# A change to a kernel

A Trainium2 kernel in Tile. Each change is traced through the code before it is run; then its result is given, and at the end why.

## The inputs

From the reference program:

~~~python
D_MODEL = 2048
BATCH = 1
SEQ = 256
DEPTH = 1
HEAD_DIM = 128
N_HEADS_A = 6
N_HEADS_B = 6
N_HEADS_C = 4
W_A = N_HEADS_A * HEAD_DIM
W_B = N_HEADS_B * HEAD_DIM
W_C = N_HEADS_C * HEAD_DIM
Q_RANK_A = 512
KV_RANK_A = 256
N_IDX_HEADS = 16
IDX_DIM = 64
TOPK_A_MAX = 256
MOBA_BLOCK = 256
MOBA_TOPK = 3
N_MEM = 256
N_ALIBI = N_HEADS_A + N_HEADS_B
N_GROUPS = 4
EXPERTS_PER_GROUP = 8
N_EXPERTS = N_GROUPS * EXPERTS_PER_GROUP
TOPK_IN_GROUP = 2
D_EXPERT = 512
Q_BLOCK = 128
ALPHA = (2 * DEPTH) ** 0.25
BETA = (8 * DEPTH) ** -0.25
NORM_EPS = 1e-5
NEG = -1e30
kernel_name = 'hybrid_dsa_moba_mem_hmoe_deepnorm'
~~~

The reference program's inputs, by name, type and shape:

~~~text
x: float32 [1, 256, 2048]
mem: float32 [1, 256, 2048]
w_mem_kv: float32 [2048, 1024]
w_in: float32 [1, 2048, 3664]
g_cq: float32 [1, 512]
g_ckv: float32 [1, 256]
g_kidx: float32 [1, 64]
b_kidx: float32 [1, 64]
w_uq: float32 [1, 512, 768]
w_uqi: float32 [1, 512, 1024]
w_ukv: float32 [1, 256, 1536]
w_up_a: float32 [1, 768, 2048]
w_up_b: float32 [1, 768, 2048]
w_up_c: float32 [1, 512, 2048]
w_gate: float32 [1, 2048, 6144]
b_gate: float32 [1, 6144]
w_o: float32 [1, 2048, 2048]
ln1_g: float32 [1, 2048]
ln1_b: float32 [1, 2048]
w_grp: float32 [1, 2048, 4]
b_grp: float32 [1, 4]
w_rt: float32 [1, 2048, 32]
b_rt: float32 [1, 32]
w1: float32 [1, 32, 2048, 512]
w3: float32 [1, 32, 2048, 512]
w2: float32 [1, 32, 512, 2048]
ln2_g: float32 [1, 2048]
ln2_b: float32 [1, 2048]
~~~

## The kernel

This version passes the check below. Parts that the changes do not touch are left out, as marked.

~~~python
from contextlib import ExitStack
import concourse.bass as bass
import concourse.tile as tile
from concourse import mybir
from concourse.masks import make_identity
from concourse._compat import with_exitstack
F32 = mybir.dt.float32
F32R = mybir.dt.float32r
BF16 = mybir.dt.bfloat16
I32 = mybir.dt.int32
U32 = mybir.dt.uint32
AF = mybir.ActivationFunctionType
ALU = mybir.AluOpType
AX = mybir.AxisListType
PSUM = bass.MemoryType.PSUM
P = 128
D = 2048
T = 256
NKT = D // P
HD = 128
HA, HB, HC = 6, 6, 4
NIH, IDIM = 16, 64
NM = 256
TOPK = T // 4
NG, EPG = 4, 8
NE = NG * EPG
DE = 512
SLOT = 32
NQ = NE // 4
ALPHA = 2.0 ** 0.25
EPS = 1e-5
BIG = 1e30
ISC = HD ** -0.5
SLOPES = [2.0 ** (-8.0 * i / (HA + HB)) for i in range(1, HA + HB + 1)]
W2D = 2 * D
NSK = 3
HALVES = 8, 11, 15
NW, NL = 36, 40
PRE = 2 * (NSK + 1)
WOL = (3, 8, 13, 18, 23, 28, 34, 41)
XL = (1, 10, 20, 30, 39)
KW = (6, 6)
SP, LATE = 3, 3
@with_exitstack
def hybrid_trunk(ctx: ExitStack, tc: tile.TileContext, xp, xT, memT, w_mem_kv, w_in, gq, gkv, g_kidx, b_kidx,
# ... lines 46 to 48 left out
    cst = ctx.enter_context(tc.tile_pool(name="cst", bufs=1))
    keep = ctx.enter_context(tc.tile_pool(name="keep", bufs=1))
    ident = cst.tile([P, P], F32, name="ident")
    make_identity(nc, ident)
    io = cst.tile([P, SLOT + 1], F32, name="io")
    nc.gpsimd.iota(io, pattern=[[1, SLOT + 1]], base=0, channel_multiplier=0, allow_small_or_imprecise_dtypes=True)
    io32, io1 = io[:, :SLOT], io[:, 1:]
    tri = cst.tile([P, P], BF16, name="tri")
    ones = cst.tile([P, P], BF16, name="ones")
    nc.vector.memset(ones, 1.0)
    nhalf = cst.tile([P, 1], F32, name="nhalf")
    nc.vector.memset(nhalf, -0.5)
    wb = ctx.enter_context(tc.tile_pool(name="wb", bufs=1))
    stt = wb.tile([P, 6 * 512], F32, name="stt")
    ph1 = ExitStack()
    cs1 = ph1.enter_context(tc.tile_pool(name="cs1", bufs=1))
    gq_s = cs1.tile([P, 4], F32, name="gq_s")
    gkv_s = cs1.tile([P, 2], F32, name="gkv_s")
    bg_s = cs1.tile([P, 48], F32, name="bg_s")
    g1p = cst.tile([P, NKT], F32, name="g1p")
    b1p = cst.tile([P, NKT], F32, name="b1p")
    g1n = cst.tile([P, NKT], F32, name="g1n")
    b1n = cst.tile([P, NKT], F32, name="b1n")
    wgr = cs1.tile([P, NKT, NW], F32, name="wgr")
    gw_s, bw_s = (cst.tile([P, NW], F32, name=n) for n in ("gw_s", "bw_s"))
    red = cs1.tile([P, 2, NW], F32, name="red")
    onf = cs1.tile([P, 1], F32, name="onf")
    def load_consts():
        nc.sync.dma_start(gq_s, gq)
        nc.sync.dma_start(gkv_s, gkv)
        nc.sync.dma_start(gki, g_kidx.partition_broadcast(P))
        nc.sync.dma_start(bki, b_kidx.partition_broadcast(P))
        nc.sync.dma_start(bg_s, bg)
        nc.sync.dma_start(g1p, ln1_gp)
        nc.sync.dma_start(b1p, ln1_bp)
        for t, r in ((g1n, 0), (b1n, 8)):
            nc.sync.dma_start(t.rearrange("p (c j) -> p c j", c=2),
                              ln_rows[r:r + 8, :].rearrange("(c a) (b j) -> (a b) c j", c=2, j=8))
    def rsqrt_eps(pool, dst, src, scale, tag):
        t = pool.tile([P, 1], F32, name=f"re_{tag}", tag="re")
        nc.vector.tensor_scalar(t, src, scale, EPS, ALU.mult, ALU.add)
        nc.gpsimd.tensor_tensor(dst, t, nhalf, ALU.pow)
    xm = ph1.enter_context(tc.tile_pool(name="xm", bufs=4))
    wsp = ph1.enter_context(tc.tile_pool(name="wsp", bufs=3))
    wks = ExitStack()
    wk = wks.enter_context(tc.tile_pool(name="wk", bufs=2))
    k2 = ctx.enter_context(tc.tile_pool(name="k2", bufs=1, side="right"))
    slots = [k2.tile([P, W2D], F32, name=f"wk{i}") for i in range(NSK)]
    mos = ExitStack()
    g8 = mos.enter_context(tc.tile_pool(name="g8", bufs=6, side="right"))
    mo = mos.enter_context(tc.tile_pool(name="mo", bufs=4, side="right"))
    ps1 = ExitStack()
    pj = ps1.enter_context(tc.tile_pool(name="pj", bufs=4, space=PSUM))
    pa = ps1.enter_context(tc.tile_pool(name="pa", bufs=3, space=PSUM))
    class Ring:
        def __init__(self, t, o, n, w):
            self.v, self.i = [t[:, o + k * w:o + (k + 1) * w] for k in range(n)], -1
        def __call__(self):
            self.i += 1
            return self.v[self.i % len(self.v)]
# ... lines 109 to 115 left out
        def __init__(self, H, L, per):
            self.Ht, self.Lt, self.per = H, L, per
        def H(self, kt, a=0, b=T):
            return self.Ht[kt // self.per][:, kt % self.per, a:b]
        def L(self, kt, a=0, b=T):
            return self.Lt[kt // self.per][:, kt % self.per, a:b]
    def split(h, l, src):
        nc.scalar.copy(h, src)
        nc.vector.tensor_tensor(l, src, h.bitcast(F32), ALU.subtract)
    def act_tiles(pool, nm):
        ts = [pool.tile([P, 8, T], F32R, name=f"{nm}{n}", tag="a") for n in ("H0", "L0", "H1", "L1")]
        return Act(ts[0::2], ts[1::2], 8)
    stg = Ring(stt, 0, 6, 512)
    def load_part(a, src, kt, n, nm, st=None):
        if st is None:
            st = stg()[:, :n * T].rearrange("p (k t) -> p k t", t=T)
        nc.sync.dma_start(st, src[:, kt:kt + n, :])
        o = kt % 8
        split(a.Ht[kt // 8][:, o:o + n, :], a.Lt[kt // 8][:, o:o + n, :], st)
    units = []
    R = {}
    def proj(src, c0, n, act, nkt, kind, evac, last=False):
# ... lines 138 to 140 left out
        for u in range(nu):
            def ld(u=u):
                st = state["s", u] = stg()
                R["ld"] = nc.sync.dma_start(st[:, :kp * n].rearrange("p (k n) -> p k n", k=kp),
                                  src[u * kp * P:(u + 1) * kp * P, c0:c0 + n].rearrange("(k p) n -> p k n", p=P))
            def sp(u=u):
                wh, wl = (wsp.tile([P, 512], F32R, name=t, tag=t) for t in ("wh", "wl"))
                split(wh[:, :kp * n], wl[:, :kp * n], state.pop(("s", u))[:, :kp * n])
                state[u] = (wh, wl)
            def mm(u=u, cs=(0, 1)):
                if u == 0:
                    state["ps"] = [pj.tile([P, 512], F32, name=f"ps{h}", tag="ps") for h in range(2 if kind == "S" or n > 256 else 1)]
# ... lines 153 to 173 left out
            def run(u=u):
                mm(u, (0,) if last and u >= nu - 3 else (0, 1))
                if u < nu - 1:
                    return
                if not last:
                    return evac(state["ps"])
                evac(state["ps"], (0,))
                mm(u - 2, (1,))
                mm(u - 1, (1,))
                logit_step(len(WO) - 1, 0)
                mm(u, (1,))
                R["fin"] = state["ps"][1]
            units.append((ld, sp, run))
    def proj_cols(src, c0, ncols, act, nkt, kind, evac):
        for o in range(0, ncols, 512):
            n = min(512, ncols - o)
            proj(src, c0 + o, n, act, nkt, kind, lambda ps, o=o, n=n: evac(ps, o, n))
    A = {}
    A["x"] = act_tiles(xm, "x")
    xst = [mo.tile([P, 8, T], F32, name=f"xst{i}", tag="a") for i in range(2)]
    X = lambda: A["x"]
    cqL = g8.tile([P, 8, T], F32R, name="cqL", tag="g")
    ckL = g8.tile([P, 8, T], F32R, name="ckL", tag="g")
# ... lines 197 to 199 left out
    wi = wk.tile([P, 2, NIH], F32, name="wi", bufs=1)
    later = []
    def latent(ps, c, n, a, gs, nm):
        sq = t512()
        ss = wk.tile([P, 1], F32, name=f"ss_{nm}", tag="ss")
        nc.scalar.activation(sq[:, :n], ps, AF.Square, accum_out=ss)
        rs = wk.tile([P, 1], F32, name=f"rs_{nm}", tag="rs")
# ... lines 207 to 209 left out
        def rest():
            tp = pa.tile([P, 4, P], F32, name=f"tp_{nm}", tag="pa")
            kn = n // P
            for k in range(kn):
                nc.tensor.transpose(tp[:, k, :], cn[:, k * P:(k + 1) * P], ident)
            cg = t512().rearrange("p (k t) -> p k t", t=P)
            nc.vector.tensor_tensor(cg[:, :kn], tp[:, :kn], gs.unsqueeze(2).to_broadcast([P, kn, P]), ALU.mult)
            split(a.Ht[0][:, 0:kn, c * P:(c + 1) * P], a.Lt[0][:, 0:kn, c * P:(c + 1) * P], cg[:, :kn])
        later.append((10, rest))
    def ev_cq(ps):
        for c in range(2):
            latent(ps[c], c, 512, A["cq"], gq_s, f"cq{c}")
    def ev_ckv(ps):
        for c in range(2):
            st = wk.tile([P, 6], F32, name=f"kst{c}", tag="kst")
            mv = wk.tile([P, 2], F32, name=f"kmv{c}", tag="kmv")
            nc.vector.bn_stats(st, ps[c][:, 256:320])
            nc.vector.bn_aggr(mv, st)
            rs = wk.tile([P, 1], F32, name=f"krs{c}", tag="rs")
# ... lines 229 to 235 left out
            def rest(c=c, kc=kc):
                tp = pa.tile([P, 512], F32, name=f"ktp{c}", tag="pa")
                nc.tensor.transpose(tp[:, :P], kc.rearrange("p a b -> p (a b)"), ident)
                nc.scalar.copy(kiT[:, c * P:(c + 1) * P], tp[:, :P])
# ... lines 240 to 243 left out
    mkv = g8.tile([P, 8, T], F32, name="mkv", tag="g")
    mk = mkv[:, 0:4]
    mv_ = mkv[:, 4:8].rearrange("p (c a) b -> p c (a b)", c=2)
    def blk_evac(dst, scale=None):
        def ev(ps, o, n):
            for b in range(0, n // P, 2):
                d = dst(o // P + b)
                s = ps[b // 2].rearrange("p (k t) -> p k t", k=2)
                if (b // 2) % 2 == 0:
                    nc.scalar.mul(d, s, 1.0 if scale is None else scale)
                else:
                    nc.vector.tensor_scalar(d, s, 1.0 if scale is None else scale, None, ALU.mult)
        return ev
    def tok_evac(dst):
        def ev(ps, o, n):
            nc.scalar.copy(dst[:, 0, o:o + n], ps[0][:, :n])
            nc.vector.tensor_copy(dst[:, 1, o:o + n], ps[1][:, :n])
        return ev
    qct = g8.tile([P, 8, T], F32, name="qct", tag="g")
    proj_cols(w_in, 3152, 512, X, NKT, "W", blk_evac(lambda b: qct[:, b:b + 2], ISC))
    M = lambda: A["m"]
    proj(w_mem_kv, 0, 512, M, NKT, "W", lambda ps: blk_evac(lambda b: mk[:, b:b + 2])(ps, 0, 512))
    proj(w_mem_kv, 512, 512, M, NKT, "S", lambda ps: tok_evac(mv_)(ps, 0, 512))
    slots.append(keep.tile([P, W2D], F32, name="wkk"))
    qa, ka = (slots[3][:, h * D:(h + 1) * D].rearrange("p (k t) -> p k t", t=T) for h in range(2))
    va = va_[:, 0:6].rearrange("p (c a) b -> p c (a b)", c=2)
    CQ, CKV = (lambda: A["cq"]), (lambda: A["ckv"])
# ... lines 271 to 275 left out
    qb = g8.tile([P, 8, T], F32, name="qb", tag="g")
    kb = g8.tile([P, 8, T], F32, name="kb", tag="g")
# ... lines 278 to 284 left out
    def mk_vb():
        t = g8.tile([P, 8, T], F32, name="vb", tag="g")
        vbt["v"] = t[:, 0:6].rearrange("p (c a) b -> p c (a b)", c=2)
# ... lines 288 to 292 left out
    def gate_evac(ps, o, n, late):
        t = gt[o // 1024]
        for b in range(n // P):
            blk = o // P + b
            nc.scalar.activation(t[:, blk % 8, :], ps[b // 2][:, b % 2 * T:b % 2 * T + T], AF.Sigmoid if late else AF.Identity,
                                 bias=bg_s[:, blk:blk + 1])
    def gate_sigmoid(k, b):
        t = gt[k][:, 2 * b:2 * b + 2].rearrange("p k t -> p (k t)")
        nc.scalar.activation(t, t, AF.Sigmoid)
    GO = [0, 2, 4, 1, 3, 5]
# ... lines 303 to 306 left out
    O = {}
    mg = {}
    class OAct:
        def __init__(self, b0):
            self.b0 = b0
        def H(self, kt, a=0, b=T):
            return O["a"].H(self.b0 + kt, a, b)
        def L(self, kt, a=0, b=T):
            return O["a"].L(self.b0 + kt, a, b)
    def up_evac(br, s):
        def gslice(b):
            return gt[b * 2 + s // 2][:, (s % 2) * 4:(s % 2) * 4 + 4, :]
        def ev(ps):
            g = gslice(br)
            for h in range(2):
                nc.vector.tensor_tensor(g[:, 2 * h:2 * h + 2], ps[h].rearrange("p (k t) -> p k t", t=T),
                                        g[:, 2 * h:2 * h + 2], ALU.mult)
            if br:
                g0 = gslice(0)
                nc.vector.tensor_tensor(g0, g0, g, ALU.add)
                if br == 2:
                    m = mg["a"]
                    o = (s % 2) * 4
                    split(m.Ht[s // 2][:, o:o + 4, :], m.Lt[s // 2][:, o:o + 4, :], g0)
# ... lines 331 to 335 left out
    WO = [(0, 512, 0), (512, 512, 4), (1024, 512, 8), (1536, 256, 12), (1792, 256, 14)]
    def load_x(i):
        o, w, kt = WO[i]
        for c in range(2):
            nc.sync.dma_start(x1p[c][:, kt:kt + w // P], xp[c * P:(c + 1) * P, kt:kt + w // P, :])
    def wo_evac(i):
        _, w, kt = WO[i]
        nj = w // P
        def ev(ps, cs=(0, 1)):
            if i + 1 == len(WO):
                for _ in last_steps(0, ps[0]):
                    pass
                return
            for c in cs:
                residual_sum(i, c, ps[c])
            for c in cs:
                for k in range(kt, kt + nj, 2):
                    row_stats(c, k)
            for c in cs:
                later.append((2, lambda c=c: logit_step(i, c)))
        return ev
    V = tc.keep_in_program_order
    def residual_sum(i, c, ps):
        _, w, kt = WO[i]
        nj = w // P
        a = x1p[c][:, kt:kt + nj]
        return nc.vector.scalar_tensor_tensor(a, a, ALPHA, ps[:, :w].rearrange("t (p j) -> t j p", j=nj),
                                              ALU.mult, ALU.add)
    def row_stats(c, k):
        return nc.vector.bn_stats(R["st"][:, c, k // 2, :], x1p[c][:, k:k + 2].rearrange("t j p -> t (j p)"))
    def last_steps(c, ps):
        V(residual_sum(len(WO) - 1, c, ps))
        yield
        V(row_stats(c, NKT - 2))
        yield
        V(nc.vector.bn_aggr(mv1[:, c], R["st"][:, c]))
        yield
        V(nc.vector.tensor_scalar(re1[:, c:c + 1], mv1[:, c, 1:2], 1.0, EPS, ALU.mult, ALU.add))
        V(nc.gpsimd.tensor_tensor(rs1[:, c:c + 1], re1[:, c:c + 1], nhalf, ALU.pow))
        yield
        V(nc.vector.tensor_scalar(nm1[:, c:c + 1], mv1[:, c, 0:1], -1.0, None, ALU.mult))
        yield
    def logit_step(i, c):
        o, w, kt = WO[i]
        nj = w // P
        if i == 0 and c == 0:
            R["lg"] = pa.tile([P, 2, 256], F32, name="lg", tag="lg", bufs=1)
        lg = R["lg"]
        tp = pa.tile([P, 4, P], F32, name=f"xt{c}{i}", tag="pa")
# ... lines 385 to 391 left out
    for i, (o, w, _) in enumerate(WO):
        proj(w_o, o, w, lambda: mg["a"], NKT, "S", wo_evac(i), last=i == len(WO) - 1)
    n7 = len(units)
    def idx_steps(c):
        if True:
            ws = P * (c + 1)
            sc = scs[c]
            for hp in range(0, 8, 2):
                pts = [pa.tile([P, 2, T], F32, name=f"ip{c}{hp}{j}", tag="pa") for j in range(2)]
# ... lines 401 to 412 left out
            m8 = wk.tile([P, 8], F32, name=f"m8{c}", tag="m8")
# ... lines 414 to 422 left out
    def head(nm, q, k, v, ob, bias, slope):
        pT = pTr().rearrange("p (k t) -> p k t", t=T)
        for c in range(2):
            ws = T if bias is None else P * (c + 1)
            sp = pa.tile([P, 512], F32, name=f"sp{nm}{c}", tag="pa")
# ... lines 428 to 433 left out
            nm_ = wk.tile([P, 1], F32, name=f"mx{nm}{c}", tag="mx")
            nc.vector.tensor_reduce(nm_, s[:, :ws], AX.X, ALU.max, negate=True)
            p = sr() if bias is None else s
            sm = wk.tile([P, 1], F32, name=f"sm{nm}{c}", tag="sm")
            nc.scalar.activation(p[:, :ws], s[:, :ws], AF.Exp, bias=nm_, accum_out=sm)
            rc = wk.tile([P, 1], F32, name=f"rc{nm}{c}", tag="rc")
# ... lines 440 to 442 left out
            tp = pa.tile([P, 2, P], F32, name=f"pp{nm}{c}", tag="pa")
# ... lines 444 to 448 left out
        op = pa.tile([P, 512], F32, name=f"op{nm}", tag="pa")
# ... lines 450 to 456 left out
    def hsl(h):
        return slice(h * HD, (h + 1) * HD)
    def attn_A(h):
        return head(f"a{h}", qa[:, h, :], ka[:, h, :], lambda sc, h=h: va[:, sc, hsl(h)], h,
                            lambda c: R[f"da{c}"], SLOPES[2 * h])
    def attn_C(h):
        return head(f"c{h}", qct[:, h, :], mk[:, h, :], lambda sc, h=h: mv_[:, sc, hsl(h)], HA + HB + h,
                            None, None)
    def attn_B(h):
        return head(f"b{h}", qb[:, h, :], kb[:, h, :], lambda sc, h=h: vbt["v"][:, sc, hsl(h)], HA + h,
                            lambda c: dist[c], SLOPES[2 * h + 1])
# ... lines 468 to 470 left out
    def step():
        k = 0
        while k < min(2, len(fill)):
            try:
                next(fill[k])
                k += 1
            except StopIteration:
                fill.pop(k)
    def emit(lo, hi, filler=False):
        for i in range(lo, hi):
            for k, lead in ((0, 5), (1, 2)):
# ... lines 482 to 497 left out
    def keep_warm(n, tag="pa"):
        t = pa.tile([P, P], F32, name="warm", tag=tag, bufs=1 if tag == "lg" else 3)
        for _ in range(n):
            nc.tensor.matmul(t, ones, ones, start=True, stop=True)
    def load_m(q):
        if q == 0:
            A["m"] = act_tiles(mo, "m")
        load_part(A["m"], memT, 2 * q, 2, "m")
    def routers():
# ... lines 507 to 519 left out
        def sums():
            ps = pa.tile([P, 2, NW], F32, name="psr", tag="pa")
            nc.tensor.matmul(ps, onf.to_broadcast([P, P]), red, start=True, stop=True)
            nc.vector.tensor_copy(gw_s, ps[:, 0, :])
            nc.vector.tensor_tensor(bw_s, ps[:, 1, :], bw_s, ALU.add)
        later.append((6, sums))
    LAST = [(0, 1024), (1024, 512), (1536, 512)]
    class Stream:
        def __init__(self, first):
# ... lines 529 to 540 left out
            else:
                self.jobs = [(k, None) for k in u]
        def add(self, ts, once=False):
            self.free += [(t, None) for t in ts]
            if once:
                self.once |= {id(t) for t in ts}
        def ready(self):
            k, h = self.jobs[self.i]
            if k in self.slot:
                old = self.slot[k][1]
            else:
                if k[0] == "n":
                    self.free = [f for f in self.free if f[0] is not self.ln]
                if not self.free:
                    return False
                old = self.free[0][1]
            return old is None or (old, 1 if h is None else h) in self.done
        def load(self):
            if R.get("ld") is None:
                return self.load_now()
            with tc.issue_after(R["ld"].ins):
                self.load_now()
        def load_now(self):
# ... lines 564 to 581 left out
            nc.sync.dma_start(t[:, sl], src[:, sl])
        def need(self, key):
            while key not in self.slot or any(j[0] == key for j in self.jobs[self.i:self.i + 8]):
                self.load()
            return self.slot[key][0]
        def used(self, keys, h=1):
            for k in keys:
                t = self.slot[k][0]
                if (k, 0) not in self.done and id(t) not in self.once:
                    self.free.append((t, k))
                self.done |= {(k, 0), (k, h)}
            while self.i < len(self.jobs) and self.ready():
                self.load()
    main = Stream(True)
# ... lines 596 to 607 left out
    fill.extend([idx_steps(0), idx_steps(1)] + [attn_A(h) for h in range(HA)] + [attn_C(h) for h in range(HC)])
    emit(n3, n4, True)
    fill.extend([attn_B(h) for h in range(HB)])
    gu = (n5 - n4) // 6
    for n, i in enumerate(GO):
        gt[i] = g8.tile([P, 8, T], F32, name=f"g{i}", tag="g")
        for k in range(gu):
            emit(n4 + n * gu + k, n4 + n * gu + k + 1, True)
            if n == LATE and k % 2 and k // 2 < 4 * LATE:
                gate_sigmoid(GO[k // 8], k // 2 % 4)
            if n >= LATE and k % 8 == 4 and main.i < PRE:
                main.load()
            if n == 4 and k == 4:
                routers()
        if n == LATE - 1:
# ... lines 623 to 629 left out
    g16 = ctx.enter_context(tc.tile_pool(name="g16", bufs=1, side="right", reuse_waits="tile"))
    slots += [g16.tile([P, W2D], F32, name=f"wg{i}") for i in range(4)]
    wx = g16.tile([P, W2D], F32, name="wx")
    x1n = [[stt[:, o:o + 1024].rearrange("t (k p) -> t k p", p=P) for o in v] for v in ((0, 1024), (2048,))]
    x1p = [wx[:, c * D:(c + 1) * D].rearrange("t (k p) -> t k p", p=P) for c in range(2)]
    w2k = ph1.enter_context(tc.tile_pool(name="w2k", bufs=2, reuse_waits="tile"))
    cs2 = ctx.enter_context(tc.tile_pool(name="cs2", bufs=1, side="right", reuse_waits="tile"))
    mv1 = cs2.tile([P, 2, 2], F32, name="mv1")
    rs1, nm1, re1, nb1 = (cs2.tile([P, 2], F32, name=n) for n in ("rs1", "nm1", "re1", "nb1"))
    lgt = cs2.tile([P, 2, NL], F32, name="lgt")
    nc.vector.memset(lgt, -3e38)
    R["xs"] = w2k.tile([P, 4, P], F32, name="xs", bufs=1)
    R["st"] = w2k.tile([P, 2, 8, 6], F32, name="st1", bufs=1)
    main.ln = slots[-1]
    main.add(slots[NSK + 1:])
    for i in range(n6, n7):
        emit(i, i + 1)
        k = i - n6
        if k in XL:
            with tc.issue_after(R["ld"].ins):
                load_x(XL.index(k))
        if k in WOL:
            main.load()
    gl, el = lgt[:, :, NE:], lgt[:, :, :NE]
    gv, ev = (cs2.tile([P, 2, 8], F32, name=n) for n in ("gv", "ev"))
    gi = ei = cs2.tile([P, 2, 8], U32, name="ei")
    gne = cs2.tile([P, 2, NG], F32, name="gne")
    def normalise(c, s, eng):
# ... lines 658 to 664 left out
        for v, d in vd:
            if eng == "a":
                V(nc.scalar.activation(d, v, AF.Identity, scale=rs1[:, c:c + 1], bias=nb1[:, c:c + 1]))
            else:
                V(nc.gpsimd.tensor_scalar(d, v, rs1[:, c:c + 1], nb1[:, c:c + 1], ALU.mult, ALU.add))
    def route_steps(c):
        v = nc.vector
# ... lines 672 to 696 left out
        ms = [(tri, 0, c), (tri, 1, c)] + ([(ones, 0, 0), (ones, 1, 0)] if c else [])
        for n, (m, k, b) in enumerate(ms):
            nc.tensor.matmul(pp[:, c], m, o2[:, b, k], start=(n == 0), stop=(n == len(ms) - 1))
        yield
        V(v.tensor_tensor(o12[:, c], o2[:, c, 0], o2[:, c, 1], ALU.add))
# ... lines 702 to 707 left out
    pp = pa.tile([P, 2, NE], F32, name="pos", tag="pa")
# ... lines 709 to 711 left out
    keep_warm(KW[0])
    logit_step(len(WO) - 1, 1)
    for k in "ababab":
        next(steps[k])
    ph1.close()
    accp = ctx.enter_context(tc.tile_pool(name="accp", bufs=1, reuse_waits="tile"))
    acc2, yb2 = (accp.tile([P, W2D], F32, name=n) for n in ("acc", "yb"))
    main.add([acc2, yb2], True)
    rt = ctx.enter_context(tc.tile_pool(name="rt", bufs=1, reuse_waits="tile"))
    ew = ctx.enter_context(tc.tile_pool(name="ew", bufs=2, reuse_waits="tile"))
    xgp = ctx.enter_context(tc.tile_pool(name="xgp", bufs=1, reuse_waits="tile"))
    x1n[1].append(xgp.tile([P, 8, P], F32, name="x1n"))
    xg = xgp.tile([P, NKT, P], F32, name="xg")
    rows = rt.tile([32, 256], F32, name="rows")
    R["ld"] = None
    acc = [acc2[:, c * D:(c + 1) * D] for c in range(2)]
    yb, hb, tmp = (yb2[:, a:b] for a, b in ((0, D), (D, D + DE), (D + 2 * DE, D + 3 * DE)))
    hT = yb2[:, D + DE:D + 2 * DE].rearrange("p (k t) -> p k t", k=4)
    main.load()
    main.load()
    nc.sync.dma_start(rows, ln_rows)
    PS = {}
    def psum2():
        ps1.close()
        for n, b in (("py", 4), ("phh", 1), ("pm", 1)):
            PS[n] = ctx.enter_context(tc.tile_pool(name=n, bufs=b, space=PSUM, reuse_waits="tile"))
    o2 = rt.tile([P, 2, 2, NE], BF16, name="o2")
    o12 = rt.tile([P, 2, NE], BF16, name="o12")
    posm1 = rt.tile([P, 2, NE], F32, name="posm1")
    S0 = rt.tile([P, 2, 4, SLOT], F32, name="S0")
# ... lines 742 to 744 left out
    for k in "caca":
        next(steps[k])
    main.add([wx])
    main.load()
    comb = rt.tile([P, 2, NE], F32, name="comb")
    ez = rt.tile([P, 2, NL], F32, name="ez")
    gs = rt.tile([P, 2], F32, name="gs")
    es = rt.tile([P, 2], F32, name="es")
    def weights():
        for sl, m in ((slice(NE, NL), gv), (slice(0, NE), ev)):
            n = sl.stop - sl.start
            nc.vector.tensor_tensor(ez[:, :, sl], lgt[:, :, sl], m[:, :, 0:1].to_broadcast([P, 2, n]), ALU.subtract)
        nc.scalar.activation(ez, ez, AF.Exp)
        nc.vector.tensor_reduce(gs, ez[:, :, NE:], AX.X, ALU.add)
# ... lines 759 to 763 left out
        pc = pa.tile([P, 512], F32, name="cnt", tag="lg", bufs=1)
        nc.tensor.matmul(pc[:, :NE], ones, o12[:, 0], start=True, stop=False)
        nc.tensor.matmul(pc[:, :NE], ones, o12[:, 1], start=False, stop=True)
        nc.vector.tensor_reduce(mxc, pc[:, :NE], AX.X, ALU.max)
        nc.vector.tensor_scalar(thr[:, :7], io1[:, :7], float(SLOT), mxc, ALU.mult, ALU.is_lt)
        nc.vector.tensor_reduce(nrf, thr[:, :7], AX.X, ALU.add)
        nc.vector.tensor_copy(nri, nrf)
    mxc = rt.tile([P, 1], F32, name="mxc")
    thr = rt.tile([P, 8], F32, name="thr")
    nrf = rt.tile([P, 1], F32, name="nrf")
    nri = rt.tile([P, 1], I32, name="nri")
    st2 = rt.tile([P, 2, 4, 6], F32, name="st2")
    def row_bcast(ps, r):
        for k in range(2):
            nc.tensor.matmul(ps[:, k * 256:(k + 1) * 256], ident[0:32, r + k:r + k + 1].to_broadcast([32, P]), rows,
                             start=True, stop=True)
    def residual(s):
        gb, bb = (PS["py"].tile([P, 512], F32, name=f"{n}{s}", tag="yp") for n in ("gb", "bb"))
        row_bcast(gb, 2 * s)
        row_bcast(bb, 8 + 2 * s)
        for c in range(2):
            a = acc[c][:, s * 512:(s + 1) * 512]
            nc.vector.tensor_tensor(tmp.rearrange("t (p j) -> t j p", j=8),
                                    x1n[c][s // 2][:, :, 64 * (s % 2):64 * (s % 2) + 64],
                                    gb.rearrange("t (p j) -> t j p", j=8), ALU.mult)
            nc.vector.tensor_tensor(tmp, tmp, bb, ALU.add)
            nc.vector.scalar_tensor_tensor(a, tmp, ALPHA, a, ALU.mult, ALU.add)
    def stats2(c, o, w):
        for k in range(o // 512, (o + w) // 512):
            nc.vector.bn_stats(st2[:, c, k, :], acc[c][:, k * 512:(k + 1) * 512])
    def moe_round(ws, first):
        def select(q):
            nc.vector.tensor_tensor(S0, posm1[:, :, 4 * q:4 * q + 4].unsqueeze(3).to_broadcast([P, 2, 4, SLOT]),
                                    io1.unsqueeze(1).unsqueeze(1).to_broadcast([P, 2, 4, SLOT]), ALU.is_equal)
            return S0
        def gather(S, k4, gp, c, pin=lambda i: i):
            for j in range(4):
                pin(nc.tensor.matmul(gp[:, j, :], x1n[c][k4 // 2][:, 4 * (k4 % 2) + j, :], S[:, c].rearrange("p e s -> p (e s)"),
                                     start=(c == 0 and j == 0), stop=(c == 1), skip_group_check=True))
        def gathered(xg, k4, gp):
            for j in range(4):
                kt = k4 * 4 + j
                if j % 2:
                    nc.scalar.activation(xg[:, kt], gp[:, j], AF.Identity, scale=g1n[:, kt:kt + 1],
                                         bias=b1n[:, kt:kt + 1])
                else:
                    nc.vector.tensor_scalar(xg[:, kt], gp[:, j], g1n[:, kt:kt + 1], b1n[:, kt:kt + 1],
                                            ALU.mult, ALU.add)
        def scatter(q, S):
            Sc = S
            ScT = ew.tile([P, 2, P], F32, name=f"ScT{q}", tag="ScT", bufs=1)
            tp = (pa.tile([P, 2, P], F32, name="sct0", tag="pa") if first and q == 0 else
                  PS["pm"].tile([P, 2, P], F32, name=f"sct{q}", tag="lt"))
            nc.vector.tensor_tensor(Sc, S, comb[:, :, 4 * q:4 * q + 4].unsqueeze(3).to_broadcast([P, 2, 4, SLOT]),
                                    ALU.mult)
            for c in range(2):
                nc.tensor.transpose(tp[:, c, :], Sc[:, c].rearrange("p e s -> p (e s)"), ident)
            nc.scalar.copy(ScT, tp)
            return ScT
        def prepare(q):
            S = select(q)
            for k4 in range(4):
                gp = PS["pm"].tile([P, 4, P], F32, name=f"gp{q}{k4}", tag="lt" if k4 % 2 else "lg")
                for c in range(2):
                    gather(S, k4, gp, c)
                gathered(xg, k4, gp)
            return S
        def hidden(q, c, k, xg, h, j0=0, j1=8):
            keys = [(k, q, c, e) for e in range(4)]
            wt = [ws.need(x).rearrange("p (j n) -> p j n", j=8) for x in keys]
            for j in range(j0, j1):
                for e in range(4):
                    nc.tensor.matmul(h[32 * e:32 * e + 32, :], xg[:, 8 * c + j, 32 * e:32 * e + 32],
                                     wt[e][:, j, :], start=(c == 0 and j == 0), stop=(c == 1 and j == 7),
                                     skip_group_check=True)
            ws.used(keys, int(j1 == 8))
        def combine(q, o, w, yp, ScT):
            sln = slice(o, o + w)
            y = yb[:, sln]
            if (o // 512) % 2:
                nc.vector.tensor_copy(y, yp[:, :w])
            else:
                nc.scalar.copy(y, yp[:, :w])
            for c in range(2):
                cp = PS["pm"].tile([P, 512], F32, name=f"cp{q}{o}{c}", tag="lg" if c else "lt")
                nc.tensor.matmul(cp[:, :w], ScT[:, c, :], y, start=True, stop=True)
                if first and q == 0:
                    nc.vector.tensor_copy(acc[c][:, sln], cp[:, :w])
                else:
                    nc.vector.tensor_tensor(acc[c][:, sln], acc[c][:, sln], cp[:, :w], ALU.add)
        if first:
            S = S0
            g0 = [pj.tile([P, 4, P], F32, name=f"g0{k}", tag="ps") for k in range(4)]
            for k4 in range(2):
# ... lines 858 to 862 left out
        for q in range(NQ):
            if first and q == 0:
                h1, h3 = (pa.tile([P, DE], F32, name=f"h{k}0", tag="pa") for k in (1, 3))
                for k4 in range(2):
                    gather(S, k4, g0[k4], 1)
                    gathered(xg, k4, g0[k4])
                hidden(0, 0, "1", xg, h1, 0, 4)
                weights()
                for k4 in range(2, 4):
# ... lines 872 to 874 left out
                    if k4 == 2:
                        hidden(0, 0, "1", xg, h1, 4)
                hidden(0, 0, "3", xg, h3)
                hidden(0, 1, "1", xg, h1)
                hidden(0, 1, "3", xg, h3)
            else:
                S = nx
                h1 = PS["phh"].tile([P, DE], F32, name=f"h1{q}", tag="h1")
                h3 = PS["phh"].tile([P, DE], F32, name=f"h3{q}", tag="h3")
                for c in range(2):
                    hidden(q, c, "1", xg, h1)
                    hidden(q, c, "3", xg, h3)
                    if first and c == 0 and q <= 4:
                        residual(q - 1)
            ScT = scatter(q, S)
            nc.scalar.activation(hb, h1, AF.Silu)
            nc.vector.tensor_tensor(hb, hb, h3, ALU.mult)
            if first and q == 0:
                psum2()
            tp = PS["pm"].tile([P, 4, P], F32, name=f"ht{q}", tag="lt")
            for k in range(4):
                nc.tensor.transpose(tp[:, k, :], hb[:, k // 2 * 256 + k % 2:(k // 2 + 1) * 256:2], ident)
            nc.vector.tensor_copy(hT, tp)
            if q + 1 < NQ and not (first and q == 0):
                nx = prepare(q + 1)
            def yp_tile(n):
                return PS["py"].tile([P, 512], F32, name=f"yp{q}{n}", tag="yp")
            if first and q == NQ - 1:
                load_ln2()
                for n, (o, w) in enumerate(LAST):
                    yps = [yp_tile(f"{n}{i}") for i in range(w // 512)]
                    for k in range(2):
                        keys = [("n", q, k, (n, h)) for h in range(w // 512)]
                        wt = [ws.need(x).rearrange("p (e j n) -> p e j n", j=2, n=w) for x in keys]
                        ne = W2D // (2 * w)
                        for j in range(2):
                            for i, yp in enumerate(yps):
                                for e in range(4):
                                    nc.tensor.matmul(yp[32 * e:32 * e + 32, :], hT[:, 2 * k + j, 32 * e:32 * e + 32],
                                                     wt[e // ne][:, e % ne, j, i * 512:(i + 1) * 512],
                                                     start=(k + j == 0), stop=(k + j == 2), skip_group_check=True)
                        ws.used(keys)
                    for i, yp in enumerate(yps):
                        combine(q, o + 512 * i, 512, yp, ScT)
                        for c in range(2):
                            stats2(c, o + 512 * i, 512)
                continue
            yps = [yp_tile(n) for n in range(4)]
            for k in range(2):
                keys = [("2", q, k, e) for e in range(4)]
                wt = [ws.need(x).rearrange("p (j n) -> p j n", j=2) for x in keys]
                for j in range(2):
                    for n in range(4):
                        for e in range(4):
                            nc.tensor.matmul(yps[n][32 * e:32 * e + 32, :], hT[:, 2 * k + j, 32 * e:32 * e + 32],
                                             wt[e][:, j, n * 512:(n + 1) * 512], start=(k + j == 0), stop=(k + j == 2),
                                             skip_group_check=True)
                ws.used(keys)
                if first and q == 0 and k == 0:
                    nx = prepare(1)
            for n in range(4):
                combine(q, n * 512, 512, yps[n], ScT)
    ln2 = [main.ln[:, :D], main.ln[:, D:]]
    def load_ln2():
        for i, t in enumerate(ln2):
            for s in range(4):
                ps = PS["phh"].tile([P, 512], F32, name=f"l2p{i}{s}", tag="h3" if s % 2 else "h1")
                row_bcast(ps, 16 + 8 * i + 2 * s)
                nc.scalar.copy(t[:, s * 512:(s + 1) * 512], ps)
    def second_norm():
        mv2 = rt.tile([P, 2, 2], F32, name="mv2")
        re2 = rt.tile([P, 2], F32, name="re2")
        rs2 = rt.tile([P, 2], F32, name="rs2")
        nb2 = rt.tile([P, 2], F32, name="nb2")
        for c in range(2):
            nc.vector.bn_aggr(mv2[:, c], st2[:, c])
            nc.vector.tensor_scalar(re2[:, c:c + 1], mv2[:, c, 1:2], 1.0, EPS, ALU.mult, ALU.add)
            nc.gpsimd.tensor_tensor(rs2[:, c:c + 1], re2[:, c:c + 1], nhalf, ALU.pow)
            nc.vector.scalar_tensor_tensor(nb2[:, c:c + 1], mv2[:, c, 0:1], -1.0, rs2[:, c:c + 1], ALU.mult, ALU.mult)
        g2, b2 = ln2
        plan = [("B", 0), ("C", 2), ("B", 4), ("E", 6), ("B", 1), ("E", 3), ("B", 5), ("B", 7)]
        for path, i in plan:
            c, sl = i % 2, slice((i // 2) * 512, (i // 2 + 1) * 512)
            a = acc[c][:, sl]
            if path == "B":
                nc.vector.scalar_tensor_tensor(a, a, mv2[:, c, 0:1], g2[:, sl], ALU.subtract, ALU.mult)
                nc.vector.scalar_tensor_tensor(a, a, rs2[:, c:c + 1], b2[:, sl], ALU.mult, ALU.add)
            else:
                nc.scalar.activation(a, a, AF.Identity, scale=rs2[:, c:c + 1], bias=nb2[:, c:c + 1])
                (nc.gpsimd if path == "C" else nc.vector).tensor_tensor(a, a, g2[:, sl], ALU.mult)
                nc.gpsimd.tensor_tensor(a, a, b2[:, sl], ALU.add)
            nc.sync.dma_start(out[c * P:(c + 1) * P, sl], a)
    moe_round(main, True)
    nr = nc.values_load(nri[0:1, 0:1], min_val=0, max_val=7)
    with tc.If(nr > 0):
        with tc.For_i(0, nr, 1):
            nc.vector.tensor_scalar(posm1, posm1, -float(SLOT), None, ALU.add)
            more = Stream(False)
            more.add([t for t in slots if t is not main.ln] + [wx])
            moe_round(more, False)
        for c in range(2):
            stats2(c, 0, D)
    second_norm()
def layout(inp):
    import numpy as np
    a = {k: np.asarray(v) for k, v in inp.items()}
    def act(v):
        return np.ascontiguousarray(v[0].T.reshape(NKT, P, T).transpose(1, 0, 2))
    def cols(v):
        return np.ascontiguousarray(v.reshape(-1, P).T)
    def perm(v):
        v = v.reshape(D, -1)
        lo = v[:1536].reshape(3, P, 4, -1).transpose(1, 0, 2, 3).reshape(P, 12, -1)
        hi = v[1536:].reshape(2, P, 2, -1).transpose(1, 0, 2, 3).reshape(P, 4, -1)
        return np.ascontiguousarray(np.concatenate([lo, hi], axis=1))
    wgr = perm(np.concatenate([a["w_rt"][0], a["w_grp"][0]], axis=1))
    bgr = np.concatenate([a["b_rt"][0], a["b_grp"][0]])
    return [
        ("xp", perm(a["x"][0].T).transpose(2, 1, 0)), ("xT", act(a["x"])), ("memT", act(a["mem"])), ("w_mem_kv", a["w_mem_kv"]),
        ("w_in", a["w_in"][0]), ("gq", cols(a["g_cq"][0])), ("gkv", cols(a["g_ckv"][0])),
        ("g_kidx", a["g_kidx"][0]), ("b_kidx", a["b_kidx"][0]), ("w_uq", a["w_uq"][0]), ("w_uqi", a["w_uqi"][0]),
        ("w_ukv", a["w_ukv"][0]), ("w_up_a", a["w_up_a"][0]), ("w_up_b", a["w_up_b"][0]),
        ("w_up_c", a["w_up_c"][0]), ("w_gate", a["w_gate"][0]), ("bg", cols(a["b_gate"][0])), ("w_o", a["w_o"][0]),
        ("w_gr", wgr),
        ("b_gr", bgr),
        ("ln1_gp", perm(a["ln1_g"][0])[:, :, 0]), ("ln1_bp", perm(a["ln1_b"][0])[:, :, 0]), ("w1", a["w1"][0]), ("w3", a["w3"][0]),
        ("w2", a["w2"][0]),
        ("ln_rows", np.concatenate([a[k][0].reshape(8, 256) for k in ("ln1_g", "ln1_b", "ln2_g", "ln2_b")])),
    ]
_OUTS = [((T, D), 'float32')]
def kernel(**inputs):
    import numpy as _np
    import concourse.bacc as _bacc
    import concourse.tile as _tile
    from concourse import mybir as _mybir
    from concourse.bass_utils import run_bass_kernel_spmd as _run
    nc = _bacc.Bacc("TRN2", target_bir_lowering=False, num_devices=1)
    arrays, args = {}, []
    for name, a in layout(inputs):
        a = _np.ascontiguousarray(a)
        arrays[f"in_{name}_dram"] = a
        args.append(nc.dram_tensor(f"in_{name}_dram", a.shape, _mybir.dt.from_np(a.dtype), kind="ExternalInput").ap())
    for i, (shape, dtype) in enumerate(_OUTS):
        dt = _mybir.dt.from_np(_np.dtype(dtype))
        args.append(nc.dram_tensor(f"out_{i}_dram", shape, dt, kind="ExternalOutput").ap())
    with _tile.TileContext(nc) as tc:
        hybrid_trunk(tc, *args)
    r = _run(nc, [arrays], core_ids=[0])
    return r.results[0]["out_0_dram"].reshape(1, T, D)
~~~

## The check

Each version is built for the chip and then run in the instruction-level simulator with its race detector on. The run must end, and the outputs must be finite and agree with the reference within bounds. A version can fail by a data race, a semaphore race, a deadlock, NaN or inf, wrong values, a read of memory that it has not written, or a refusal by the build. The simulator fills memory that was never written with NaN and refuses most reads of bytes that still belong to an earlier tile. Tile gives a tile its slot at its first write; tiles of one tag take their slots in the order in which the code first writes them, while other ready work may be reordered; a deadlock over slots is found when the kernel is built.

## Change 1, to the kernel above

~~~diff
--- before.py
+++ after.py
@@ -837,10 +837,10 @@
                                      wt[e][:, j, :], start=(c == 0 and j == 0), stop=(c == 1 and j == 7),
                                      skip_group_check=True)
             ws.used(keys, int(j1 == 8))
-        def combine(q, o, w, yp, ScT):
+        def combine(q, o, w, yp, ScT, then=None):
             sln = slice(o, o + w)
             y = yb[:, sln]
-            if (o // 512) % 2:
+            if (o // 512) % 2 and then is None:
                 nc.vector.tensor_copy(y, yp[:, :w])
             else:
                 nc.scalar.copy(y, yp[:, :w])
@@ -851,6 +851,8 @@
                     nc.vector.tensor_copy(acc[c][:, sln], cp[:, :w])
                 else:
                     nc.vector.tensor_tensor(acc[c][:, sln], acc[c][:, sln], cp[:, :w], ALU.add)
+                if then:
+                    then(c)
         if first:
             S = S0
             g0 = [pj.tile([P, 4, P], F32, name=f"g0{k}", tag="ps") for k in range(4)]
@@ -900,25 +902,7 @@
             def yp_tile(n):
                 return PS["py"].tile([P, 512], F32, name=f"yp{q}{n}", tag="yp")
             if first and q == NQ - 1:
-                load_ln2()
-                for n, (o, w) in enumerate(LAST):
-                    yps = [yp_tile(f"{n}{i}") for i in range(w // 512)]
-                    for k in range(2):
-                        keys = [("n", q, k, (n, h)) for h in range(w // 512)]
-                        wt = [ws.need(x).rearrange("p (e j n) -> p e j n", j=2, n=w) for x in keys]
-                        ne = W2D // (2 * w)
-                        for j in range(2):
-                            for i, yp in enumerate(yps):
-                                for e in range(4):
-                                    nc.tensor.matmul(yp[32 * e:32 * e + 32, :], hT[:, 2 * k + j, 32 * e:32 * e + 32],
-                                                     wt[e // ne][:, e % ne, j, i * 512:(i + 1) * 512],
-                                                     start=(k + j == 0), stop=(k + j == 2), skip_group_check=True)
-                        ws.used(keys)
-                    for i, yp in enumerate(yps):
-                        combine(q, o + 512 * i, 512, yp, ScT)
-                        for c in range(2):
-                            stats2(c, o + 512 * i, 512)
-                continue
+                return last_slices(q, hT, ScT, yp_tile, combine)
             yps = [yp_tile(n) for n in range(4)]
             for k in range(2):
                 keys = [("2", q, k, e) for e in range(4)]
@@ -934,7 +918,24 @@
                     nx = prepare(1)
             for n in range(4):
                 combine(q, n * 512, 512, yps[n], ScT)
-    ln2 = [main.ln[:, :D], main.ln[:, D:]]
+    def last_slices(q, hT, ScT, yp_tile, combine):
+        wt = {k: t.rearrange("p (e j n) -> p e j n", j=2, n=LAST[k[3][0]][1])
+              for k, (t, _) in main.slot.items() if k[0] == "n"}
+        assert main.i == len(main.jobs) and len(wt) == 2 * sum(w // 512 for _, w in LAST)
+        def go(after, combine=combine):
+            for n, (o, w) in enumerate(LAST):
+                yps = [yp_tile(f"{n}{i}") for i in range(w // 512)]
+                ne = W2D // (2 * w)
+                for k in range(2):
+                    for j in range(2):
+                        for i, yp in enumerate(yps):
+                            for e in range(4):
+                                nc.tensor.matmul(yp[32 * e:32 * e + 32, :], hT[:, 2 * k + j, 32 * e:32 * e + 32],
+                                                 wt["n", q, k, (n, e // ne)][:, e % ne, j, i * 512:(i + 1) * 512],
+                                                 start=(k + j == 0), stop=(k + j == 2), skip_group_check=True)
+                for i, yp in enumerate(yps):
+                    after(o // 512 + i, lambda o=o + 512 * i, yp=yp, **kw: combine(q, o, 512, yp, ScT, **kw))
+        return go
     def load_ln2():
         for i, t in enumerate(ln2):
             for s in range(4):
@@ -942,10 +943,6 @@
                 row_bcast(ps, 16 + 8 * i + 2 * s)
                 nc.scalar.copy(t[:, s * 512:(s + 1) * 512], ps)
     def second_norm():
-        mv2 = rt.tile([P, 2, 2], F32, name="mv2")
-        re2 = rt.tile([P, 2], F32, name="re2")
-        rs2 = rt.tile([P, 2], F32, name="rs2")
-        nb2 = rt.tile([P, 2], F32, name="nb2")
         for c in range(2):
             nc.vector.bn_aggr(mv2[:, c], st2[:, c])
             nc.vector.tensor_scalar(re2[:, c:c + 1], mv2[:, c, 1:2], 1.0, EPS, ALU.mult, ALU.add)
@@ -964,9 +961,78 @@
                 (nc.gpsimd if path == "C" else nc.vector).tensor_tensor(a, a, g2[:, sl], ALU.mult)
                 nc.gpsimd.tensor_tensor(a, a, b2[:, sl], ALU.add)
             nc.sync.dma_start(out[c * P:(c + 1) * P, sl], a)
-    moe_round(main, True)
+    mv2 = rt.tile([P, 2, 2], F32, name="mv2")
+    nm2, re2, rs2, nb2 = (rt.tile([P, 2], F32, name=n) for n in ("nm2", "re2", "rs2", "nb2"))
+    dg = yb2[:, D:D + DE].rearrange("p (k t) -> p k t", t=P)
+    V2 = tc.keep_in_program_order
+    def fast_tail(go):
+        g2, b2 = ln2
+        ws = {}
+        def piece(c, i):
+            return acc[c][:, i * 512:(i + 1) * 512]
+        def prefill(c, i, t):
+            ws[c, i] = t
+            V2(nc.tensor.matmul(t, ident, b2[:, i * 512:(i + 1) * 512], start=True, stop=False))
+        def chain(c):
+            V2(nc.vector.bn_stats(st2[:, c, 3, :], piece(c, 3)))
+            V2(nc.vector.bn_aggr(mv2[:, c], st2[:, c]))
+            V2(nc.vector.tensor_scalar(re2[:, c:c + 1], mv2[:, c, 1:2], 1.0, EPS, ALU.mult, ALU.add))
+            V2(nc.gpsimd.tensor_tensor(rs2[:, c:c + 1], re2[:, c:c + 1], nhalf, ALU.pow))
+            V2(nc.vector.tensor_scalar(nm2[:, c:c + 1], mv2[:, c, 0:1], -1.0, None, ALU.mult))
+        def after(i, comb_):
+            if i < 3:
+                comb_()
+                for c in range(2):
+                    stats2(c, i * 512, 512)
+                    if (c, i) != (1, 2):
+                        nc.vector.tensor_tensor(piece(c, i), piece(c, i), g2[:, i * 512:(i + 1) * 512], ALU.mult)
+                if i == 0:
+                    prefill(0, 0, PS["phh"].tile([P, 512], F32, name="w00", tag="h1"))
+                    prefill(1, 0, PS["phh"].tile([P, 512], F32, name="w10", tag="h3"))
+                return
+            comb_(then=chain)
+        go(after)
+        for c, i in ((0, 1), (0, 2), (1, 1)):
+            prefill(c, i, PS["py"].tile([P, 512], F32, name=f"w{c}{i}", tag="yp"))
+        for c in range(2):
+            V2(nc.scalar.activation(nb2[:, c:c + 1], rs2[:, c:c + 1], AF.Identity, scale=nm2[:, c:c + 1]))
+            V2(nc.scalar.activation(dg[:, c], ident, AF.Identity, scale=nb2[:, c:c + 1]))
+            if c == 0:
+                V2(nc.scalar.activation(dg[:, 2], ident, AF.Identity, scale=rs2[:, 0:1]))
+        for c, i in ((0, 0), (0, 1), (1, 0), (0, 2), (1, 1)):
+            whole = i and c == 0
+            V2(nc.tensor.matmul(ws[c, i], dg[:, c], g2[:, i * 512:(i + 1) * 512], start=False, stop=not whole))
+            if whole:
+                V2(nc.tensor.matmul(ws[c, i], dg[:, 2], piece(c, i), start=False, stop=True))
+        def store(c, i):
+            nc.sync.dma_start(out[c * P:(c + 1) * P, i * 512:(i + 1) * 512], piece(c, i))
+        def first_op(c, i):
+            a = piece(c, i)
+            V2(nc.vector.scalar_tensor_tensor(a, a, mv2[:, c, 0:1], g2[:, i * 512:(i + 1) * 512],
+                                              ALU.subtract, ALU.mult))
+        def last_op(c, i):
+            a = piece(c, i)
+            V2(nc.vector.scalar_tensor_tensor(a, a, rs2[:, c:c + 1], ws.get((c, i), b2[:, i * 512:(i + 1) * 512]),
+                                              ALU.mult, ALU.add))
+            store(c, i)
+        first_op(0, 3)
+        first_op(1, 3)
+        last_op(0, 3)
+        last_op(0, 0)
+        first_op(1, 2)
+        last_op(1, 3)
+        for i in (1, 2):
+            V2(nc.scalar.copy(piece(0, i), ws[0, i]))
+            store(0, i)
+        last_op(1, 2)
+        last_op(1, 0)
+        last_op(1, 1)
+    ln2 = [main.ln[:, :D], main.ln[:, D:]]
+    go = moe_round(main, True)
+    load_ln2()
     nr = nc.values_load(nri[0:1, 0:1], min_val=0, max_val=7)
-    with tc.If(nr > 0):
+    with tc.If(nr > 0) as cmp:
+        go(lambda i, comb_: comb_())
         with tc.For_i(0, nr, 1):
             nc.vector.tensor_scalar(posm1, posm1, -float(SLOT), None, ALU.add)
             more = Stream(False)
@@ -974,7 +1040,9 @@
             moe_round(more, False)
         for c in range(2):
             stats2(c, 0, D)
-    second_norm()
+        second_norm()
+    with cmp.Else():
+        fast_tail(go)
 def layout(inp):
     import numpy as np
     a = {k: np.asarray(v) for k, v in inp.items()}
~~~

### Trace

1. Hunks in order.
 - `combine` gains `then=None`. With it set, the copy into `yb` goes to ScalarE and `then(c)` runs after each `acc` add.
 - In `moe_round`, the last-slice block for `first and q == NQ - 1` becomes `return last_slices(...)`.
 - `last_slices` collects weights from `main.slot`, asserts a count, and returns the closure `go`, which holds `hT`, `ScT`, `yp_tile`, `combine`.
 - `second_norm` loses its tiles; `mv2, nm2, re2, rs2, nb2` move out to `rt`, and `dg` is a view of `yb2[:, D:D+DE]`.
 - `fast_tail` is new: PSUM tags `h1`, `h3`, `yp`, matmuls onto prefilled banks, stores.
 - At the end: `go = moe_round(main, True)`, then `load_ln2()`. `go` is called inside `tc.If(nr > 0)` before the `For_i`, and through `fast_tail(go)` in `cmp.Else()`.

2. Weights in `last_slices`. Keys are `("n", q, k, (n, h))`. The widths 1024, 512, 512 give 2+1+1 = 4 per k, so 8 over k = 0, 1, and the assertion wants 2·4 = 8. Slots outside `ln`: wk0..2, wkk, wg0..2 and wx, which is 8. The last `hidden(7, 1, "3")` ends in `ws.used(keys, 1)`, whose `while` keeps loading while `ready()`. By then every non-"n" key is done, and `self.free` drops `self.ln` for "n" jobs. Eight jobs fit eight tiles on the printed lines. The job list in `Stream.__init__` and the body of `load_now` are left out, so the order of the jobs is not checked further.

3. Indexing. For w = 1024, `ne = 4096 // 2048 = 2`, so e = 0..3 reads h = 0,0,1,1 with `e % 2`. For w = 512, `ne = 4` and h = 0 always. `after` receives i = 0, 1 (n = 0), 2 (n = 1), 3 (n = 2), at offsets 0, 512, 1024, 1536. That matches the removed block. `start=(k + j == 0)` and `stop=(k + j == 2)` are carried over unchanged.

4. Is the arithmetic of the fast tail right? The prefill puts `b2` in a bank through `ident` with `start=True`. Then `dg[:, c]`, which is diag(nb2), adds -mean·rs·g2. For (0,1) and (0,2), diag(rs2) times the piece, already multiplied by g2, is added, and `nc.scalar.copy` takes the sum. For (0,0), (1,0), (1,1), `last_op` computes a·rs + bank, with a = x·g2. For (0,3), (1,3), (1,2), `first_op` gives (x-mean)·g2, and `last_op` adds `b2` from SBUF. Piece (1,2) is the one skipped by `(c, i) != (1, 2)`, so it is not multiplied twice. All eight pieces are stored once each. The statistics are taken before the multiply, in program order on the same bytes, so Tile orders them.

5. PSUM banks and operands. `py` has 4, `phh` has `h1`, `h3`, `pm` has `lt`, `lg`: 8 banks. In the Else branch yp00, yp01, yp10, yp20 use the four `yp` slots. w01, w02, w11 then follow them, and w00, w10 follow the last `l2p` tiles of `h1` and `h3`. In the Else branch each bank holds one accumulation group at a time in each 32-partition quadrant, so the first matmul's clear of the bank on the quadrants it writes (the Trainium skill, PSUM — Partial Sum Buffer) harms no other. `scalar_tensor_tensor` has one PSUM input, and GpSimd touches only `re2`, `rs2`, `nhalf` in SBUF. These operands are legal.

6. `dg` overlays `hb`. The last reads of `hb` in that round are the transposes into `tp`, before `go` exists. `hT` lies at D+DE..D+2DE and `yb` at 0..D, so `dg[:, 0..2]` overlaps neither. `dg[:, 0]`, `dg[:, 1]`, `dg[:, 2]` are each written by ScalarE before the matmul that reads them.

7. Which values made before the If now live across both branches? `hT` is a view of `yb2`, the weights are views of `slots` and `wx`, and `g2`, `b2` are views of `main.ln`: these are single tiles without tag rotation. `yp` tiles are made inside each call of `go`. `ScT` differs: `ScT = ew.tile([P, 2, P], F32, name=f"ScT{q}", tag="ScT", bufs=1)`. It is a pool tile with one slot, captured by `go` for q = 7.

8. Trace that one slot in program order.
 - First round, q = 7: `nc.scalar.copy(ScT, tp)` writes ScT7, which holds the slot.
 - If body: `go(lambda i, comb_: comb_())` reads ScT7 in eight `cp` matmuls.
 - For_i body: `moe_round(more, False)` calls `scatter(0, S)`, whose `nc.scalar.copy(ScT, tp)` is the first write of a new tile of tag `ScT`. It needs the slot back from ScT7. Later q = 1..7 rotate through it.
 - Else body: `fast_tail(go)` calls `combine(q, o, 512, yp, ScT, **kw)`, and `nc.tensor.matmul(cp[:, :w], ScT[:, c, :], y, ...)` reads ScT7 again, eight more times.

9. Could the slot come free before the loop's `scatter(0)`? A tile's release depends on every instruction that accesses it. ScT7's last accessors are the Else matmuls, written after the If body. The new ScT0 sits inside the For_i in the If body, and an If's body is scheduled as one unit that cannot interleave with instructions outside it. So ScT0 waits for a release that waits for the Else matmuls, and the Else follows the If. At run time only one branch executes, but the slot order is settled during the build, where both branches are instructions. In the earlier version the last reader of ScT7 was the `combine` of the LAST loop, ahead of `tc.If`, so the release preceded the loop. The pool's `bufs=2` does not help, because the tile call gives `bufs=1`.

10. Do other tags form the same shape? `h1`, `h3`: the `l2p` tiles end at `nc.scalar.copy(t[...], ps)`, before the If. `lt`, `lg`: `ht7` ends at `nc.vector.tensor_copy(hT, tp)`. `yp`: nothing is held across branches. `ScT` is alone.

11. Order inside `fast_tail`. VectorE's pinned chains for c = 0 and 1 precede `first_op`. ScalarE needs `rs2`, `nm2` from the chains, and PE needs `dg`, then VectorE needs `ws`. The prefills into `yp` wait for copies already emitted. No pinned instruction waits on a later one of its own engine.

12. Weighing. The arithmetic, indices, banks and operands hold on the printed lines. The one fault found is the single-slot `ScT`, kept live into Else while the If body's loop must take its slot. It does not depend on timing, and it would be met during the build. The remaining doubt is whether the builder treats the two branches as exclusive for releases, which no printed line shows. The forecast is a slot deadlock found at build.

Verdict before the run: it deadlocks (chance of passing: 24 in 100).

### Result

The version deadlocked.

~~~text
DeadlockException: Deadlock detected!
Tile ScT0_12069 (needed by I-11849, BassTileLoopBlock from kernel.py::1036) is waiting for a slot of tag 'ScT' of pool 'ew' (bufs=1); all of that tag's slots are held by ScT7_11692.
If the tiles on a line above must be live at the same time, raise bufs= for their tag or give some of them another tag.
  line 1088, in kernel: with _tile.TileContext(nc) as tc:
~~~

## Trying a fix

Steps 8 and 9 found it: ScT0_12069, needed by the loop block I-11849, waits for the one slot of tag ScT in pool ew, which ScT7_11692 keeps for `go`. ScT7 needs storage outside that tag; the unused columns of `yb2` supply it.

~~~diff
--- before.py
+++ after.py
@@ -812,5 +812,8 @@
         def scatter(q, S):
             Sc = S
-            ScT = ew.tile([P, 2, P], F32, name=f"ScT{q}", tag="ScT", bufs=1)
+            if first and q == NQ - 1:
+                ScT = yb2[:, D + 3 * DE:D + 3 * DE + 2 * P].rearrange("p (c t) -> p c t", c=2)
+            else:
+                ScT = ew.tile([P, 2, P], F32, name=f"ScT{q}", tag="ScT", bufs=1)
             tp = (pa.tile([P, 2, P], F32, name="sct0", tag="pa") if first and q == 0 else
                   PS["pm"].tile([P, 2, P], F32, name=f"sct{q}", tag="lt"))
~~~

ScT6 is last read before the If, so the loop's ScT0 can take the slot. Columns 3584 to 3839 of `yb2` lie past `tmp` and hold no printed view; its early use as a weight slot is over by q = 7, and no space is added. A left-out use of those columns, or a second fault in the branches that the deadlock hid, remains possible, but passing is more likely. Chance of passing: 77 in 100.

The patched version passed the check.

The run confirms that the q = 7 transpose can stay alive into both branches once it leaves tag `ScT`; the patched version was not run on a chip. The patch cures the fault. The deferred slices and both branches are kept, and no overlap is given up on the printed lines. That columns 3584 to 3839 of `yb2` are unused was read from printed lines only. The build's message names two other mends: more `bufs` for the tag, or another tag for one of the tiles. Neither was tried here.

## Why change 1 failed

The deciding rule is that a tile's slot comes free only after all its accessors in the code, and that a tile written before an If and used inside it keeps its slot until the If ends. The rule comes from Tile's releases, and the build's message bears it out.

Before the change, the last readers of the q = 7 tile were the `combine` calls of the `LAST` loop, which stood ahead of `tc.If`. The slot was therefore free before the loop asked for it.

On a chip. The build stops while the instructions are being ordered, so no program exists and nothing reaches a chip.

The trace in hindsight. The trace's forecast was right, by the right cause. Steps 7 to 9 decided it. Their counts hold: eight `cp` matmuls per call of `go` (four slices, two c). So do the eight weight keys of step 2 and the eight banks of step 5. One slip changes nothing: step 1 says that `nm2` moves out of `second_norm` to `rt`, but `nm2` is new, and the other four were tiles of `rt` already. The result does not settle the doubt of step 12: `ScT7` is written before the If and read by `go` in the If body too, ahead of the loop. Step 2 left the job order open, because `Stream.__init__` and `load_now` are left out; the patched version, which keeps those lines, passed. Step 10's finding that `ScT` is alone agrees with the message, which lists one tag, and with the patched version, which moves only that tile and passes.

To carry over. When a pool tile written before an If is read in its body or in its Else, count its slot as held through the whole If body. Then check whether that body, in a loop or not, must first-write another tile of the same tag while tiles held in this way take all of the tag's slots; if so, that alone deadlocks the build.
